# A change to a kernel

A Trainium2 kernel in Tile for eight cores. Each change is traced through the code before it is run; then its result is given, and at the end why.

## The reference

~~~python
import jax, jax.numpy as jnp
from jax import lax
import numpy as np
D_MODEL = 1024
BATCH = 1
SEQ = 512
DEPTH = 2
PLE_DIM = 256
N_MIXERS = 2
N_FOX_LAYERS = (DEPTH + 1) // 2
N_DIL_LAYERS = DEPTH // 2
FOX_HEADS = 16
FOX_HEAD_DIM = D_MODEL // FOX_HEADS
FOX_WIDTH = FOX_HEADS * FOX_HEAD_DIM
FOX_IN = 4 * FOX_WIDTH + FOX_HEADS
QUERY_BLOCK = 128
FORGET_BIAS_CENTER = 2.0
DIL_PATTERN = ((128, 1), (512, 4), (2048, 16))
DIL_GROUPS = len(DIL_PATTERN)
DIL_HEADS_PER_GROUP = 8
DIL_HEAD_DIM = D_MODEL // DIL_HEADS_PER_GROUP
DIL_HEADS = DIL_GROUPS * DIL_HEADS_PER_GROUP
DIL_QKV = DIL_HEADS * DIL_HEAD_DIM
DIL_WIDTH = DIL_HEADS_PER_GROUP * DIL_HEAD_DIM
DIL_IN = 3 * DIL_QKV + DIL_WIDTH
ALIBI_MAX_EXP = 8.0
RMS_EPS = 1e-6
kernel_name = "fox_dilated_hybrid_trunk"
def rms_norm(x, g):
    xf = x.astype(jnp.float32)
    y = xf * lax.rsqrt(jnp.mean(xf * xf, axis=-1, keepdims=True) + RMS_EPS)
    return (y * g.astype(jnp.float32)).astype(x.dtype)
def alibi_slopes(n):
    return 2.0 ** (-ALIBI_MAX_EXP * jnp.arange(1, n + 1, dtype=jnp.float32) / n)
def fox_mixer(h, w_in, b_f, w_out):
    B, S, _ = h.shape
    proj = h @ w_in
    q = proj[..., :FOX_WIDTH].reshape(B, S, FOX_HEADS, FOX_HEAD_DIM)
    k = proj[..., FOX_WIDTH:2 * FOX_WIDTH].reshape(B, S, FOX_HEADS, FOX_HEAD_DIM)
    v = proj[..., 2 * FOX_WIDTH:3 * FOX_WIDTH].reshape(B, S, FOX_HEADS, FOX_HEAD_DIM)
    z = proj[..., 3 * FOX_WIDTH:4 * FOX_WIDTH]
    f_logit = proj[..., 4 * FOX_WIDTH:]
    log_f = jax.nn.log_sigmoid((f_logit + b_f).astype(jnp.float32))
    c = jnp.cumsum(log_f, axis=1)
    nb = S // QUERY_BLOCK
    qb = q.reshape(B, nb, QUERY_BLOCK, FOX_HEADS, FOX_HEAD_DIM).transpose(1, 0, 2, 3, 4)
    cqb = c.reshape(B, nb, QUERY_BLOCK, FOX_HEADS).transpose(1, 0, 3, 2)
    qpos = jnp.arange(S).reshape(nb, QUERY_BLOCK)
    kpos = jnp.arange(S)
    ck = c.transpose(0, 2, 1)
    scale = FOX_HEAD_DIM ** -0.5
    def block(args):
        qi, ci, pi = args
        s = jnp.einsum('bqhd,bkhd->bhqk', qi, k).astype(jnp.float32) * scale
        s = s + ci[..., None] - ck[:, :, None, :]
        s = jnp.where((kpos[None, :] <= pi[:, None])[None, None], s, -jnp.inf)
        pr = jax.nn.softmax(s, axis=-1)
        return jnp.einsum('bhqk,bkhd->bqhd', pr.astype(v.dtype), v)
    o = lax.map(block, (qb, cqb, qpos))
    o = o.transpose(1, 0, 2, 3, 4).reshape(B, S, FOX_WIDTH)
    return (o * jax.nn.silu(z)) @ w_out
def dilated_window_attention(q, k, v, slopes, window, dilation):
    B, S, Hg, hd = q.shape
    L = S // dilation
    nW = window // dilation
    nb = -(-L // nW)
    Lp = nb * nW
    Bd = B * dilation
    def to_blocks(t):
        t = t.reshape(B, L, dilation, Hg, hd).transpose(0, 2, 1, 3, 4).reshape(Bd, L, Hg, hd)
        t = jnp.pad(t, ((0, 0), (0, Lp - L), (0, 0), (0, 0)))
        return t.reshape(Bd, nb, nW, Hg, hd)
    def with_prev(t):
        prev = jnp.pad(t, ((0, 0), (1, 0), (0, 0), (0, 0), (0, 0)))[:, :-1]
        return jnp.concatenate([prev, t], axis=2)
    qb = to_blocks(q)
    kk = with_prev(to_blocks(k))
    vv = with_prev(to_blocks(v))
    i = jnp.arange(nW)[:, None]
    j = jnp.arange(2 * nW)[None, :]
    dist = nW + i - j
    key_pos = (jnp.arange(nb)[:, None, None] - 1) * nW + j[None]
    valid = (dist >= 0)[None] & (dist <= nW)[None] & (key_pos >= 0)
    bias = -slopes.astype(jnp.float32)[:, None, None] * (dist * dilation).astype(jnp.float32)
    scale = hd ** -0.5
    s = jnp.einsum('znqhd,znkhd->znhqk', qb, kk).astype(jnp.float32) * scale + bias[None, None]
    s = jnp.where(valid[None, :, None], s, -jnp.inf)
    lse = jax.nn.logsumexp(s, axis=-1, keepdims=True)
    pr = jnp.exp(s - lse)
    o = jnp.einsum('znhqk,znkhd->znqhd', pr.astype(v.dtype), vv)
    o = o.reshape(Bd, Lp, Hg, hd)[:, :L]
    o = o.reshape(B, dilation, L, Hg, hd).transpose(0, 2, 1, 3, 4).reshape(B, S, Hg, hd)
    lse = lse[..., 0].transpose(0, 1, 3, 2).reshape(Bd, Lp, Hg)[:, :L]
    lse = lse.reshape(B, dilation, L, Hg).transpose(0, 2, 1, 3).reshape(B, S, Hg)
    return o, lse
def dilated_mixer(h, w_in, w_out):
    B, S, _ = h.shape
    proj = h @ w_in
    shp = (B, S, DIL_GROUPS, DIL_HEADS_PER_GROUP, DIL_HEAD_DIM)
    q = proj[..., :DIL_QKV].reshape(shp)
    k = proj[..., DIL_QKV:2 * DIL_QKV].reshape(shp)
    v = proj[..., 2 * DIL_QKV:3 * DIL_QKV].reshape(shp)
    z = proj[..., 3 * DIL_QKV:]
    slopes = alibi_slopes(DIL_HEADS).reshape(DIL_GROUPS, DIL_HEADS_PER_GROUP)
    outs, lses = [], []
    for g, (window, dilation) in enumerate(DIL_PATTERN):
        o, l = dilated_window_attention(q[:, :, g], k[:, :, g], v[:, :, g], slopes[g], window, dilation)
        outs.append(o)
        lses.append(l)
    wts = jax.nn.softmax(jnp.stack(lses), axis=0)
    o = jnp.sum(wts[..., None] * jnp.stack(outs).astype(jnp.float32), axis=0)
    o = o.astype(h.dtype).reshape(B, S, DIL_WIDTH)
    return (o * jax.nn.silu(z)) @ w_out
def setup_float32(seed: int = 0) -> dict:
    key = jax.random.key(0)
    ks = jax.random.split(key, 14)
    f32 = jnp.float32
    nrm = lambda k, shape, fan_in: jax.random.normal(k, shape, f32) * fan_in ** -0.5
    return {
        "x": jax.random.normal(ks[0], (BATCH, SEQ, D_MODEL), f32),
        "p": jax.random.normal(ks[1], (DEPTH, BATCH, SEQ, PLE_DIM), f32),
        "fox_norm": 1.0 + 0.02 * jax.random.normal(ks[2], (N_FOX_LAYERS, D_MODEL), f32),
        "fox_w_in": nrm(ks[3], (N_FOX_LAYERS, D_MODEL, FOX_IN), D_MODEL),
        "fox_b_f": FORGET_BIAS_CENTER + 0.5 * jax.random.normal(ks[4], (N_FOX_LAYERS, FOX_HEADS), f32),
        "fox_w_out": nrm(ks[5], (N_FOX_LAYERS, FOX_WIDTH, D_MODEL), FOX_WIDTH),
        "dil_norm": 1.0 + 0.02 * jax.random.normal(ks[6], (N_DIL_LAYERS, D_MODEL), f32),
        "dil_w_in": nrm(ks[7], (N_DIL_LAYERS, D_MODEL, DIL_IN), D_MODEL),
        "dil_w_out": nrm(ks[8], (N_DIL_LAYERS, DIL_WIDTH, D_MODEL), DIL_WIDTH),
        "ple_w_up": nrm(ks[9], (DEPTH, PLE_DIM, D_MODEL), PLE_DIM),
        "ple_w_gate": nrm(ks[10], (DEPTH, D_MODEL, D_MODEL), D_MODEL),
        "final_norm": 1.0 + 0.02 * jax.random.normal(ks[11], (D_MODEL,), f32),
    }
def reference_float32(x, p, fox_norm, fox_w_in, fox_b_f, fox_w_out, dil_norm, dil_w_in, dil_w_out,
              ple_w_up, ple_w_gate, final_norm):
    h = x
    for i in range(DEPTH):
        j = i // N_MIXERS
        if i % N_MIXERS == 0:
            h = h + fox_mixer(rms_norm(h, fox_norm[j]), fox_w_in[j], fox_b_f[j], fox_w_out[j])
        else:
            h = h + dilated_mixer(rms_norm(h, dil_norm[j]), dil_w_in[j], dil_w_out[j])
        h = h + (p[i] @ ple_w_up[i]) * jax.nn.sigmoid(h @ ple_w_gate[i])
    return rms_norm(h, final_norm)
_drawn_inputs = setup_float32
def setup_float32(seed=0):
    import zlib
    import numpy as np
    out = dict(_drawn_inputs(seed))
    spreads = {}
    factors = {'fox_norm': 7.237, 'dil_norm': 8.0, 'final_norm': 2.831}
    for name, (base, spread) in spreads.items():
        noise = np.random.default_rng([zlib.crc32(name.encode()), seed]).standard_normal(out[name].shape)
        drawn = base * np.exp(spread * noise) if base else spread * noise
        out[name] = __import__('jax').numpy.asarray(drawn.astype(out[name].dtype))
    for name, factor in factors.items():
        out[name] = (out[name] * factor).astype(out[name].dtype)
    return out
def setup_inputs():
    return {k: jnp.asarray(v).astype(jnp.bfloat16) for k, v in setup_float32(0).items()}
def reference(**inputs):
    out = reference_float32(**{k: v.astype(jnp.float32) for k, v in inputs.items()})
    return jax.tree.map(lambda v: v.astype(jnp.bfloat16), out)
~~~

## The kernel

This version passes the check below.

~~~python
import numpy as np
import ml_dtypes
from concourse import mybir
import concourse.bass as bass
from concourse.libnrt import PhysicalAddress
from concourse.replica_groups import get_dma_mask_from_physical, logical_to_physical_core_id
BF = mybir.dt.bfloat16
HF = mybir.dt.float16
F32 = mybir.dt.float32
ACT = mybir.ActivationFunctionType
OP = mybir.AluOpType
ET = mybir.EngineType
GROUPS = [list(range(8))]
EPS = 1e-6
NEG = -1e30
def input_shard_spec():
    return {}
def _dil_bias():
    slopes = 2.0 ** (-8.0 * np.arange(1, 25, dtype=np.float64) / 24.0)
    i = np.arange(128)[:, None]
    j = np.arange(128)[None, :]
    tab = np.zeros((8, 128, 9, 128), np.float32)
    for c in range(8):
        for b in range(7):
            d = 4 * (i - j) + 3 - b
            tab[c, :, b] = np.where((d >= 0) & (d <= 128), -slopes[c] * d, NEG)
        d = 4 * (i - j)
        tab[c, :, 7] = np.where(d >= 0, -slopes[8 + c] * d, NEG)
        tab[c, :, 8] = np.where((d >= 0) & (d % 16 == 0), -slopes[16 + c] * d, NEG)
    return tab.reshape(8 * 128, 9 * 128)
def kernel(tc, ins, outs):
    nc = tc.nc
    out = outs[0]
    eye = np.eye(128, dtype=np.float32)
    tri = np.triu(np.ones((128, 128), np.float32))
    causal = np.where(tri.T > 0, 0.0, NEG)
    cst_b = nc.inline_tensor(np.concatenate([eye, causal, tri], axis=1).astype(ml_dtypes.bfloat16), name="cst_b")
    sel = np.zeros((6, 2, 128), np.float32)
    sel[0:3, 0] = 1.0
    sel[3:6, 1] = 1.0
    cst_s = nc.inline_tensor(sel.reshape(6, 256).astype(ml_dtypes.bfloat16), name="cst_s")
    dil_tab = nc.inline_tensor(_dil_bias(), name="dil_tab")
    def after(dma, gate):
        if gate is not None:
            tc.add_manual_dep(dma.ins, gate.ins.name, mybir.DependencyInfo(mybir.DependencyClass.Sync, mybir.DependencyReason.DATA), reason="keep the DMA queues free for the exchange")
        return dma
    with (
        tc.sbuf_pool(name="sb", bufs=1) as sb,
        tc.sbuf_pool(name="wk", bufs=2) as wk,
        tc.psum_pool(name="pp", bufs=8) as pp,
        tc.manual_schedule(engines={ET.SP, ET.PE, ET.Activation, ET.DVE, ET.Pool}),
    ):
        def bank(shape, dt, name):
            return pp.tile(shape, dt, name=name, tag="bank")
        x = sb.tile([128, 4, 1024], BF, name="x", tag="x")
        xsrc = ins["x"][0].rearrange("(t p) c -> t p c", p=128)
        cb = sb.tile([128, 384], BF, name="cb")
        gl = sb.tile([8, 128], BF, name="gl")
        nc.scalar.dma_start(out=x[:, 0, :], in_=xsrc[0])
        nc.scalar.dma_start(out=cb[:], in_=cst_b[:, :])
        identb, maskb = cb[:, 0:128], cb[:, 128:256]
        nc.scalar.dma_start(out=gl[:], in_=ins["fox_norm"][0].rearrange("(k p) -> k p", p=128))
        pid = nc.sync.partition_id()
        res, half = pid // 2, (pid % 2) * 64
        fsrc = ins["fox_w_in"][0, :, 0:4096].rearrange("(kt p) (s c) -> p kt s c", p=128, c=1024)
        fsrc2 = ins["fox_w_in"][0].rearrange("(kt p) c -> p kt c", p=128)
        wf = [sb.tile([128, 8, 128], BF, name=f"wf{s}") for s in range(4)]
        wff = sb.tile([128, 8, 2], BF, name="wff")
        def load_wf(s):
            nc.sync.dma_start(out=wf[s][:], in_=fsrc[:, :, s, bass.ds(pid * 128, 128)])
        selb = sb.tile([6, 2, 128], BF, name="selb")
        nc.scalar.dma_start(out=selb[:], in_=cst_s[:, :].rearrange("p (h c) -> p h c", h=2))
        load_wf(1)
        for t in range(1, 4):
            nc.sync.dma_start(out=x[:, t, :], in_=xsrc[t])
        nc.sync.dma_start(out=wff[:], in_=fsrc2[:, :, bass.ds(pid * 2 + 4096, 2)])
        bfb = sb.tile([128, 2], BF, name="bfb")
        nc.sync.dma_start(out=bfb[:], in_=ins["fox_b_f"][0:1, bass.ds(pid * 2, 2)].to_broadcast([128, 2]))
        load_wf(0)
        load_wf(2)
        load_wf(3)
        xs = sb.tile([64, 1024], BF, name="xs")
        psh = [sb.tile([64, 256], BF, name=f"psh{i}") for i in range(2)]
        wo, wg, wu = [], [], []
        def load_layer(i, w_out):
            nc.sync.dma_start(out=psh[i][:], in_=ins["p"][i, 0].rearrange("(i r) c -> i r c", r=4)[bass.ds(half, 64), bass.ds(res, 1), :])
            u = sb.tile([128, 2, 1024], BF, name=f"wu{i}", tag="wu")
            nc.sync.dma_start(out=u[:], in_=ins["ple_w_up"][i].rearrange("(kt p) c -> p kt c", p=128))
            a = sb.tile([128, 8, 1024], BF, name=f"wo{i}", tag="wo")
            asrc = w_out[0].rearrange("(kt p) c -> p kt c", p=128)
            g = sb.tile([128, 8, 1024], BF, name=f"wg{i}", tag="wg")
            gsrc = ins["ple_w_gate"][i].rearrange("(kt p) c -> p kt c", p=128)
            for d, s in ((a, asrc), (g, gsrc)):
                for q in range(4):
                    nc.sync.dma_start(out=d[:, 2 * q:2 * q + 2, :], in_=s[:, 2 * q:2 * q + 2, :])
            wo.append(a), wg.append(g), wu.append(u)
        nc.sync.dma_start(out=xs[:], in_=ins["x"][0].rearrange("(i r) c -> i r c", r=4)[bass.ds(half, 64), bass.ds(res, 1), :])
        load_layer(0, ins["fox_w_out"])
        gd = sb.tile([16, 128], BF, name="gd")
        nc.sync.dma_start(out=gd[0:8, :], in_=ins["dil_norm"][0].rearrange("(k p) -> k p", p=128))
        nc.sync.dma_start(out=gd[8:16, :], in_=ins["final_norm"][:].rearrange("(k p) -> k p", p=128))
        wd = sb.tile([128, 10, 8, 128], BF, name="wd")
        dsrc = ins["dil_w_in"][0].rearrange("(kt p) (s c) -> p kt s c", p=128, c=1024)
        def load_wd(s, gate):
            after(nc.sync.dma_start(out=wd[:, s], in_=dsrc[:, :, s, bass.ds(pid * 128, 128)]), gate)
        for s in (0, 3, 1, 4):
            load_wd(s, None)
        mhalf = sb.tile([128, 4], F32, name="mhalf")
        nc.gpsimd.memset(mhalf[:], -0.5)
        onesb = sb.tile([128, 512], BF, name="onesb")
        nc.vector.memset(onesb[:], 1.0)
        warm = sb.tile([128, 1], F32, name="warm")
        nc.scalar.activation(warm[:], mhalf[:, 0:1], ACT.Exp)
        onesf = sb.tile([128, 128], F32, name="onesf")
        nc.gpsimd.memset(onesf[:], 1.0)
        epsf = sb.tile([1, 128], F32, name="epsf")
        nc.gpsimd.memset(epsf[:], 1024 * EPS)
        v_sb = sb.tile([128, 4, 2, 65], HF, name="v_sb")
        nc.gpsimd.memset(v_sb[:, :, :, 64:65], 1.0)
        vd = sb.tile([128, 4, 3, 129], HF, name="vd")
        nc.gpsimd.memset(vd[:, :, :, 128:129], 2.0)
        identf = sb.tile([128, 128], F32, name="identf")
        nc.gpsimd.tensor_copy(identf[:], identb)
        identh = sb.tile([128, 128], HF, name="identh")
        nc.gpsimd.tensor_copy(identh[:], identb)
        def spin(n):
            scr = bank([128, 512], F32, "spin")
            for _ in range(n):
                nc.tensor.matmul(scr[:], lhsT=onesb[:, 0:128], rhs=onesb[:], start=True, stop=True, skip_group_check=True)
        spin(5)
        gp = bank([128, 8], BF, "gps")
        nc.tensor.transpose(gp[:], gl[:], identb[0:8, 0:8])
        gfox32 = sb.tile([128, 8], F32, name="gfox32")
        nc.vector.tensor_copy(gfox32[:], gp[:])
        gsc = sb.tile([128, 8], F32, name="gsc")
        gda = sb.tile([128, 8], F32, name="gda")
        ghi = sb.tile([128, 8], F32, name="ghi")
        glo = sb.tile([128, 8], F32, name="glo")
        nc.vector.tensor_scalar(gsc[:], gfox32[:], 2097153.0, None, OP.mult)
        nc.vector.tensor_tensor(gda[:], gsc[:], gfox32[:], OP.subtract)
        nc.vector.tensor_tensor(ghi[:], gsc[:], gda[:], OP.subtract)
        nc.vector.tensor_tensor(glo[:], gfox32[:], ghi[:], OP.subtract)
        whi = [sb.tile([128, 8, 128], HF, name=f"whi{s}", tag=f"hT{s}") for s in range(2)]
        wlo = [sb.tile([128, 8, 128], HF, name=f"wlo{s}", tag=f"hT{2+s}") for s in range(2)]
        def g_on_pool(dst, src, g, k0, k1):
            nc.gpsimd.tensor_tensor(dst[:, k0:k1], src[:, k0:k1], g[:, k0:k1].unsqueeze(2).to_broadcast([128, k1 - k0, 128]), OP.mult)
        ss = sb.tile([128, 5], F32, name="ss")
        rstd = sb.tile([128, 4], F32, name="rstd")
        msq = sb.tile([128, 4], F32, name="msq")
        hrstd = sb.tile([128, 4], F32, name="hrstd")
        xT = sb.tile([128, 8, 512], BF, name="xT", tag="xT")
        def xtrans(t, j0=0, j1=8):
            tp = bank([128, j1 - j0, 128], BF, "tp")
            for j in range(j0, j1):
                nc.tensor.transpose(tp[:, j - j0, :], x[:, t, 128 * j:128 * j + 128], identb)
            return tp
        kps = bank([128, 512], F32, "kps")
        def kmm(t):
            ts = slice(t * 128, (t + 1) * 128)
            for part in range(2):
                for kt in range(8):
                    nc.tensor.matmul(kps[:, ts], lhsT=(whi, wlo)[part][1][:, kt, :], rhs=xT[:, kt, ts],
                                     start=t == 0 and kt == 0 and part == 0, stop=kt == 7 and part == 1, skip_group_check=True)
        def junk():
            return wk.tile([128, 1024], BF, name="junk", tag="sm", bufs=4)
        tp0 = xtrans(0)
        nc.scalar.activation(junk()[:], x[:, 0, :], ACT.Square, accum_out=ss[:, 0:1])
        nc.vector.tensor_copy(xT[:, :, 0:128], tp0[:])
        spin(1)
        g_on_pool(wlo[1], wf[1], glo, 0, 8)
        for kt in range(8):
            nc.vector.tensor_scalar(whi[1][:, kt, :], wf[1][:, kt, :], ghi[:, kt:kt + 1], None, OP.mult)
        tp1 = xtrans(1)
        nc.scalar.activation(junk()[:], x[:, 1, :], ACT.Square, accum_out=ss[:, 1:2])
        nc.vector.tensor_copy(xT[:, :, 128:256], tp1[:])
        kmm(0)
        tp2 = xtrans(2)
        nc.scalar.activation(junk()[:], x[:, 2, :], ACT.Square, accum_out=ss[:, 2:3])
        nc.vector.tensor_copy(xT[:, :, 256:384], tp2[:])
        kmm(1)
        tp3 = [xtrans(3, 0, 4), xtrans(3, 4, 8)]
        nc.scalar.activation(junk()[:, 0:512], x[:, 3, 0:512], ACT.Square, accum_out=ss[:, 3:4])
        nc.vector.tensor_tensor_reduce(junk()[:, 0:512], x[:, 3, 512:1024], x[:, 3, 512:1024], 1.0, 0.0, OP.mult, OP.add, ss[:, 4:5])
        nc.scalar.copy(xT[:, 0:4, 384:512], tp3[0][:])
        nc.vector.tensor_copy(xT[:, 4:8, 384:512], tp3[1][:])
        nc.vector.tensor_tensor(ss[:, 3:4], ss[:, 3:4], ss[:, 4:5], OP.add)
        nc.vector.tensor_scalar(msq[:], ss[:, 0:4], 1.0 / 1024, EPS, OP.mult, OP.add)
        wfh = sb.tile([128, 8, 2], HF, name="wfh")
        nc.gpsimd.tensor_tensor(wfh[:], wff[:], gfox32[:].unsqueeze(2).to_broadcast([128, 8, 2]), OP.mult)
        nc.gpsimd.tensor_tensor(rstd[:], msq[:], mhalf[:], OP.pow)
        fps = bank([128, 4, 2], F32, "fps")
        kmm(2)
        for t in range(4):
            for kt in range(8):
                nc.tensor.matmul(fps[:, t, :], lhsT=xT[:, kt, t * 128:(t + 1) * 128], rhs=wfh[:, kt, :],
                                 start=t == 0 and kt == 0, stop=kt == 7, skip_group_check=True)
        kmm(3)
        for kt in range(8):
            nc.vector.tensor_scalar(whi[0][:, kt, :], wf[0][:, kt, :], ghi[:, kt:kt + 1], None, OP.mult)
        for kt in range(5):
            nc.scalar.activation(wlo[0][:, kt, :], wf[0][:, kt, :], ACT.Copy, scale=glo[:, kt:kt + 1])
        g_on_pool(wlo[0], wf[0], glo, 5, 8)
        wv = [sb.tile([128, 8, 128], HF, name=f"wvz{s}") for s in range(2)]
        for s in range(2):
            g_on_pool(wv[s], wf[2 + s], gfox32, 0, 8)
        y = sb.tile([128, 4, 2], F32, name="y")
        nc.vector.tensor_tensor(y[:], fps[:], rstd[:].unsqueeze(2).to_broadcast([128, 4, 2]), OP.mult)
        nc.vector.tensor_tensor(y[:], y[:], bfb[:].unsqueeze(1).to_broadcast([128, 4, 2]), OP.add)
        mn = sb.tile([128, 8], F32, name="mn")
        yf = y[:].rearrange("p t h -> p (t h)")
        nc.vector.scalar_tensor_tensor(mn[:], yf, -1.0, yf, OP.mult, OP.min)
        ee = sb.tile([128, 8], F32, name="ee")
        nc.scalar.activation(ee[:], mn[:], ACT.Exp)
        ll = sb.tile([128, 8], F32, name="ll")
        nc.scalar.activation(ll[:], ee[:], ACT.Ln, bias=1.0)
        nc.scalar.activation(warm[:], ll[:, 0:1], ACT.Exp, scale=-1.0)
        lf = sb.tile([128, 4, 2], F32, name="lf")
        l3 = sb.tile([128, 4, 2, 3], BF, name="l3")
        lr = sb.tile([128, 4, 2], F32, name="lr")
        cc_ = sb.tile([128, 4, 2], F32, name="cc_")
        qps = bank([128, 512], F32, "qps")
        def qmm(part, k0, k1):
            for kt in range(k0, k1):
                nc.tensor.matmul(qps[:], lhsT=(whi, wlo)[part][0][:, kt, :], rhs=xT[:, kt, :], start=kt == 0 and part == 0, stop=kt == 7 and part == 1)
        r3 = sb.tile([128, 4, 3], BF, name="r3")
        rr = sb.tile([128, 4], F32, name="rr")
        nc.vector.tensor_copy(r3[:, :, 0], rstd[:])
        nc.vector.tensor_tensor(rr[:], rstd[:], r3[:, :, 0], OP.subtract)
        nc.vector.tensor_copy(r3[:, :, 1], rr[:])
        nc.vector.tensor_tensor(r3[:, :, 2], rr[:], r3[:, :, 1], OP.subtract)
        nc.vector.tensor_scalar(hrstd[:], rstd[:], 0.5, None, OP.mult)
        qmm(0, 0, 4)
        rtp = bank([3, 512], BF, "rtp")
        for t in range(4):
            nc.tensor.transpose(rtp[:, t * 128:(t + 1) * 128], r3[:, t, :], identb)
        rT = sb.tile([3, 512], BF, name="rT")
        nc.vector.tensor_copy(rT[:], rtp[:])
        nc.vector.scalar_tensor_tensor(lf[:].rearrange("p t h -> p (t h)"), yf, 0.0, ll[:], OP.min, OP.subtract)
        nc.vector.tensor_copy(l3[:, :, :, 0], lf[:])
        nc.vector.tensor_tensor(lr[:], lf[:], l3[:, :, :, 0], OP.subtract)
        nc.vector.tensor_copy(l3[:, :, :, 1], lr[:])
        nc.vector.tensor_tensor(l3[:, :, :, 2], lr[:], l3[:, :, :, 1], OP.subtract)
        qmm(0, 4, 8)
        rb_ps = bank([128, 512], F32, "rb")
        nc.tensor.matmul(rb_ps[:], lhsT=onesb[0:3, 0:128], rhs=rT[:], start=True, stop=True)
        cps = bank([128, 4, 2, 3], F32, "cps")
        nc.tensor.matmul(cps[:].rearrange("p t h k -> p (t h k)"), lhsT=cb[:, 256:384], rhs=l3[:].rearrange("p t h k -> p (t h k)"), start=True, stop=False, skip_group_check=True)
        for t in range(3):
            src = l3[:, t].rearrange("p h k -> p (h k)").unsqueeze(1).to_broadcast([128, 3 - t, 6])
            nc.tensor.matmul(cps[:, t + 1:4].rearrange("p t h k -> p t (h k)"), lhsT=onesb[:, 0:128], rhs=src, start=False, stop=t == 2, skip_group_check=True)
        rbc = sb.tile([128, 512], F32, name="rbc")
        nc.vector.tensor_copy(rbc[:], rb_ps[:])
        c3 = sb.tile([128, 4, 2, 3], BF, name="c3")
        cr = sb.tile([128, 4, 2], F32, name="cr")
        nc.vector.tensor_reduce(cc_[:], cps[:], axis=mybir.AxisListType.X, op=OP.add)
        nc.vector.tensor_scalar(c3[:, :, :, 0], cc_[:], -1.0, None, OP.mult)
        nc.vector.scalar_tensor_tensor(cr[:], cc_[:], -1.0, c3[:, :, :, 0], OP.mult, OP.subtract)
        nc.vector.tensor_copy(c3[:, :, :, 1], cr[:])
        nc.vector.tensor_tensor(c3[:, :, :, 2], cr[:], c3[:, :, :, 1], OP.subtract)
        kf = sb.tile([128, 512], F32, name="kf")
        nc.vector.tensor_tensor(kf[:], kps[:], rbc[:], OP.mult)
        qmm(1, 0, 4)
        ctp = bank([6, 512], BF, "ctp")
        for t in range(4):
            nc.tensor.transpose(ctp[:, t * 128:(t + 1) * 128], c3[:, t].rearrange("p h k -> p (h k)"), identb)
        cT = sb.tile([6, 512], BF, name="cT")
        nc.scalar.copy(cT[:], ctp[:])
        qmm(1, 4, 8)
        qf = sb.tile([128, 512], F32, name="qf")
        for cs in (slice(384, 512), slice(0, 384)):
            nc.vector.scalar_tensor_tensor(qf[:, cs], qps[:, cs], 0.125, rbc[:, cs], OP.mult, OP.mult)
        ncb = sb.tile([128, 2, 512], F32, name="ncb", tag="ncb")
        for h in range(2):
            cp = bank([128, 512], F32, "np_")
            nc.tensor.matmul(cp[:], lhsT=selb[:, h, :], rhs=cT[:], start=True, stop=True)
            if h == 0:
                nc.vector.tensor_copy(ncb[:, h, :], cp[:])
            else:
                nc.scalar.copy(ncb[:, h, :], cp[:])
        sz = sb.tile([128, 4, 128], F32, name="sz")
        gated = sb.tile([128, 4, 128], HF, name="gated")
        gT = sb.tile([128, 512], HF, name="gT")
        prs, pTs, sps, vps, ops_, rds = {}, {}, {}, {}, {}, {}
        def vz(t):
            vp = bank([128, 2, 128], F32, "vp")
            for s in range(2):
                for kt in range(8):
                    nc.tensor.matmul(vp[:, s, :], lhsT=xT[:, kt, t * 128:(t + 1) * 128], rhs=wv[s][:, kt, :], start=s == 0 and kt == 0, stop=kt == 7, skip_group_check=True)
            vps[t] = vp
        def vz_out(t):
            vp = vps[t]
            nc.scalar.activation(v_sb[:, t, :, 0:64], vp[:, 0, :].rearrange("p (h d) -> p h d", h=2), ACT.Copy, scale=rstd[:, t:t + 1])
            nc.scalar.activation(sz[:, t, :], vp[:, 1, :], ACT.Tanh, scale=hrstd[:, t:t + 1])
        def vz_gate(t):
            nc.vector.scalar_tensor_tensor(sz[:, t, :], sz[:, t, :], 1.0, vps[t][:, 1, :], OP.add, OP.mult)
            if t < 2:
                nc.gpsimd.tensor_scalar(sz[:, t, :], sz[:, t, :], hrstd[:, t:t + 1], None, OP.mult)
        def scores(t):
            n = 128 * (t + 1)
            sp = [bank([128, 512], F32, "sp") for _ in range(2)]
            for h in range(2):
                hs = slice(64 * h, 64 * h + 64)
                nc.tensor.matmul(sp[h][:, 0:n], lhsT=qf[hs, t * 128:(t + 1) * 128], rhs=kf[hs, 0:n], start=True, stop=False)
            for h in range(2):
                nc.tensor.matmul(sp[h][:, n - 128:n], lhsT=identb, rhs=maskb, start=False, stop=True)
            sps[t] = sp
        def softmax(t):
            n = 128 * (t + 1)
            for h in range(2):
                sm = wk.tile([128, 512], F32, name="sm", tag="sm", bufs=4)
                mx = wk.tile([128, 1], F32, name="mx", bufs=4)
                nc.vector.tensor_tensor_reduce(sm[:, 0:n], sps[t][h][:, 0:n], ncb[:, h, 0:n], -1.0, 3e38, OP.add, OP.min, mx[:])
                pr = wk.tile([128, 512], HF, name="pr", tag="pr", bufs=8)
                nc.scalar.activation(pr[:, 0:n], sm[:, 0:n], ACT.Exp, bias=mx[:], scale=-1.0)
                prs[t, h] = pr
        def ptrans(t, act=False):
            n = 128 * (t + 1)
            pT = wk.tile([128, 2, 512], HF, name="pT", tag="pT", bufs=4)
            for h in range(2):
                tp = bank([128, 512], HF, "tph")
                for b in range(t + 1):
                    nc.tensor.transpose(tp[:, b * 128:(b + 1) * 128], prs[t, h][:, b * 128:(b + 1) * 128], identh[:])
                (nc.scalar.copy if act and h else nc.vector.tensor_copy)(pT[:, h, 0:n], tp[:, 0:n])
            pTs[t] = pT
        def pv(t):
            op = bank([128, 2, 65], F32, "op")
            for h in range(2):
                for b in range(t + 1):
                    nc.tensor.matmul(op[:, h, :], lhsT=pTs[t][:, h, b * 128:(b + 1) * 128], rhs=v_sb[:, b, h, :], start=h == 0 and b == 0, stop=b == t, skip_group_check=True)
            ops_[t] = op
        def gate_r(*ts):
            for t in ts:
                rds[t] = wk.tile([128, 2], F32, name="rd", bufs=4)
                nc.vector.reciprocal(rds[t][:], ops_[t][:, :, 64])
        def gate_s(t):
            nc.vector.tensor_scalar(rds[t][:], rds[t][:], hrstd[:, t:t + 1], None, OP.mult)
        def gate_o(t):
            for h in range(2):
                nc.vector.scalar_tensor_tensor(gated[:, t, 64 * h:64 * h + 64], ops_[t][:, h, 0:64], rds[t][:, h:h + 1], sz[:, t, 64 * h:64 * h + 64], OP.mult, OP.mult)
        def gtrans(t):
            tp = bank([128, 128], HF, "tg")
            nc.tensor.transpose(tp[:], gated[:, t, :], identh[:])
            nc.scalar.copy(gT[:].rearrange("p (r i) -> p r i", r=4)[:, :, 32 * t:32 * t + 32], tp[:].rearrange("p (i r) -> p r i", r=4))
        squ = sb.tile([128, 8, 64], BF, name="squ")
        sqh = sb.tile([128, 8, 64], BF, name="sqh")
        inv0 = sb.tile([128, 1], F32, name="inv0")
        s0 = sb.tile([64, 1], F32, name="s0")
        s0t = bank([128, 512], F32, "s0p")
        s0p = s0t[:, 0:1]
        def colsum(dst, src, n=2, stop=False):
            for h in range(n):
                nc.tensor.matmul(dst[64 * h:64 * h + 64], lhsT=src, rhs=onesb[:, 0:1], start=False, stop=stop, skip_group_check=True)
        HALF = (4, 5)
        PIECES = ((0, 1), (1, 2), (2, 4), (4, 6), (6, 8))
        def tail_pre(i, residual, mid=lambda: None):
            hp = [bank([128, n, 64], F32, "hp") for n in (HALF[i], 8 - HALF[i])]
            residual(hp)
            tp = bank([128, 2, 64], BF, "tpl")
            for kk in range(2):
                nc.tensor.transpose(tp[:, kk, :], psh[i][:, kk * 128:(kk + 1) * 128], identb[0:64, 0:64])
            mid()
            pT = sb.tile([128, 2, 64], BF, name=f"plT{i}")
            nc.vector.tensor_copy(pT[:], tp[:])
            up = bank([128, 8, 64], F32, "up")
            for j in range(8):
                for kk in range(2):
                    nc.tensor.matmul(up[:, j, :], lhsT=wu[i][:, kk, 128 * j:128 * j + 128], rhs=pT[:, kk, :], start=j == 0 and kk == 0, stop=kk == 1, skip_group_check=True)
            ups = sb.tile([128, 8, 64], F32, name="ups")
            if i == 0:
                nc.scalar.activation(squ[:], up[:], ACT.Square)
            nc.vector.tensor_scalar(ups[:], up[:], 0.5, None, OP.mult)
            if i == 0:
                nc.tensor.matmul(s0p, lhsT=epsf[:], rhs=onesf[0:1, 0:1], start=True, stop=False, skip_group_check=True)
                spin(2)
                for kt in range(8):
                    colsum(s0p, squ[:, kt, :])
            return hp, ups
        def tail_post(i, ga, hp, ups, send=None):
            h1b = sb.tile([128, 8, 64], BF, name="h1b")
            n0 = HALF[i]
            gps = [bank([128, n, 64], F32, "gp") for n in (n0, 8 - n0)]
            def gmm(kh, j0, j1):
                for jo in range(j0, j1):
                    for k in range(4 * kh, 4 * kh + 4):
                        nc.tensor.matmul(gps[jo // n0][:, jo % n0, :], lhsT=wg[i][:, k, 128 * jo:128 * jo + 128], rhs=h1b[:, k, :], start=k == 0 and jo % n0 == 0, stop=k == 7, skip_group_check=True)
            for j in range(8):
                for kt in range(8):
                    nc.tensor.matmul(hp[j // n0][:, j % n0, :], lhsT=wo[i][:, kt, 128 * j:128 * j + 128], rhs=ga[:, kt, :], start=False, stop=kt == 7, skip_group_check=True)
                if j == n0 - 1:
                    nc.scalar.copy(h1b[:, 0:n0, :], hp[0][:])
            nc.vector.tensor_copy(h1b[:, n0:8, :], hp[1][:])
            if i == 0:
                nc.scalar.activation(sqh[:, 0:4], h1b[:, 0:4], ACT.Square)
                nc.scalar.activation(sqh[:, 4:8], h1b[:, 4:8], ACT.Square)
                nc.vector.tensor_tensor(sqh[:, 0:4], sqh[:, 0:4], sqh[:, 4:8], OP.add)
                gmm(0, 0, 6)
                gmm(1, 0, 4)
                gmm(0, 6, 8)
                for kt in range(4):
                    colsum(s0p, sqh[:, kt, :], 1, kt == 3)
                gmm(1, 4, 8)
            else:
                gmm(0, 0, 8)
                gmm(1, 0, 8)
            th = sb.tile([128, 8, 64], F32, name="th")
            h2 = sb.tile([128, 8, 64], F32, name=f"h2_{i}")
            sq = sb.tile([128, 8, 64], BF, name="sq")
            sp = bank([128, 1], F32, "ssq")
            nc.tensor.matmul(sp[:], lhsT=epsf[:], rhs=onesf[0:1, 0:1], start=True, stop=False, skip_group_check=True)
            qs = (slice(0, n0), slice(n0, 8))
            rs = sb.tile([128, 1], F32, name="rs")
            ms = sb.tile([128, 1], F32, name="ms")
            def th_(q):
                nc.scalar.activation(th[:, qs[q]], gps[q][:], ACT.Tanh, scale=0.5)
            def up_(q):
                nc.vector.scalar_tensor_tensor(th[:, qs[q]], th[:, qs[q]], 1.0, ups[:, qs[q]], OP.add, OP.mult)
            def h2_(q):
                nc.vector.tensor_tensor(h2[:, qs[q]], th[:, qs[q]], hp[q][:], OP.add)
                nc.scalar.activation(sq[:, qs[q]], h2[:, qs[q]], ACT.Square)
            def ssq(q):
                for j in range(8)[qs[q]]:
                    colsum(sp, sq[:, j, :], 1 if i else 2, j == 7)
            if i == 0:
                m0 = sb.tile([128, 1], F32, name="m0")
                th_(0)
                nc.scalar.copy(m0[0:64], s0p[0:64])
                nc.gpsimd.tensor_tensor(s0[:], m0[0:64], mhalf[0:64, 0:1], OP.pow)
                th_(1)
                for kt in range(4):
                    nc.tensor.matmul(s0p[64:128], lhsT=sqh[:, kt, :], rhs=onesb[:, 0:1], start=False, stop=kt == 3, skip_group_check=True)
                rp = s0t[:, 64:128]
                nc.tensor.matmul(rp, lhsT=s0[:].to_broadcast([64, 128]), rhs=identf[0:64, 0:64], start=False, stop=True, skip_group_check=True)
                spin(6)
                up_(0)
                h2_(0)
                hn = sb.tile([128, 8, 64], HF, name="hn")
                for q, (j0, j1) in enumerate(PIECES):
                    for j in range(j0, j1):
                        nc.vector.scalar_tensor_tensor(hn[:, j], h2[:, j], g32[:, 0, j:j + 1], rp, OP.mult, OP.mult)
                    send(q, hn[:, j0:j1, :].rearrange("p a b -> p (a b)"))
                    if j1 == 4:
                        up_(1)
                        h2_(1)
                nc.scalar.copy(m0[64:128], s0p[64:128])
                nc.vector.reciprocal(inv0[:], m0[:])
                ssq(0)
                return h2, (sp, ms, rs, inv0, ssq)
            hg = sb.tile([128, 8, 64], BF, name="hg")
            th_(0)
            th_(1)
            up_(0)
            up_(1)
            h2_(0)
            h2_(1)
            spin(3)
            ssq(0)
            ssq(1)
            for q in range(2):
                nc.vector.tensor_tensor(hg[:, qs[q]], h2[:, qs[q]], g32[:, i, qs[q]].unsqueeze(2).to_broadcast([128, len(range(8)[qs[q]]), 64]), OP.mult)
            nc.scalar.copy(ms[:], sp[:])
            nc.gpsimd.tensor_tensor(rs[:], ms[:], mhalf[:, 0:1], OP.pow)
            hrow = sb.tile([64, 8, 128], BF, name="hrow")
            tps = [bank([64, n, 128], BF, "tpo") for n in (5, 3)]
            for j in range(8):
                nc.tensor.transpose(tps[j // 5][:, j % 5, :], hg[:, j, :], identb)
            nc.vector.tensor_scalar(hrow[:, 0:5], tps[0][:], rs[0:64], None, OP.mult)
            nc.scalar.activation(hrow[:, 5:8], tps[1][:], ACT.Copy, scale=rs[0:64])
            return None, hrow
        def scale_out(sp, ms, rs, inv0, ssq):
            cown = sb.tile([128, 65], F32, name="cown")
            ssq(1)
            qk(1, 2)
            nc.scalar.copy(ms[:], sp[:])
            nc.gpsimd.tensor_tensor(ms[:], ms[:], inv0[:], OP.mult)
            nc.gpsimd.tensor_tensor(cown[:, 64:65], ms[:], mhalf[:, 0:1], OP.pow)
            cp = bank([128, 64], F32, "cp")
            nc.tensor.matmul(cp[:], lhsT=cown[0:64, 64:65].to_broadcast([64, 128]), rhs=identf[0:64, 0:64], start=True, stop=True)
            nc.scalar.copy(cown[:, 0:64], cp[:])
            return cown
        def a2a(src, name):
            ga = sb.tile([128, 8, 64], HF, name=name)
            with tc.collective(replica_groups=GROUPS, shared_outs=[ga[:]], sems=1) as cc:
                (recv,) = cc.sems
                inc = cc.remote_dma_broadcast_einops(ga[:], src[:].rearrange("p (s f) -> p s f", s=8), remote_sem=recv, rearrange="R p S f -> S p R f")
                cc.wait_inc(recv, inc, acquire=[ga[:]])
            return ga
        def res0(hp):
            for j in range(8):
                nc.tensor.matmul(hp[j // 4][:, j % 4, :], lhsT=xs[:, 128 * j:128 * j + 128], rhs=identb[0:64, 0:64], start=j % 4 == 0, stop=False, skip_group_check=True)
        g32 = sb.tile([128, 2, 8], F32, name="g32")
        scores(3)
        softmax(3)
        scores(0)
        softmax(0)
        scores(1)
        softmax(1)
        scores(2)
        softmax(2)
        vz(0)
        vz_out(0)
        vz(1)
        vz_out(1)
        ptrans(3)
        ptrans(0)
        ptrans(1)
        vz_gate(0)
        vz_gate(1)
        ptrans(2, True)
        vz(2)
        vz_out(2)
        pv(0)
        pv(1)
        gate_r(0, 1)
        gate_o(0)
        gate_o(1)
        vz(3)
        vz_out(3)
        pv(2)
        vz_gate(2)
        gate_r(2)
        gtrans(0)
        gtrans(1)
        gate_s(2)
        pv(3)
        gate_o(2)
        gate_r(3)
        vz_gate(3)
        gate_s(3)
        spin(3)
        gate_o(3)
        gdp = bank([128, 16], BF, "gdp")
        nc.tensor.transpose(gdp[:], gd[:], identb[0:16, 0:16])
        def mid0():
            gtrans(2)
            gtrans(3)
        hp, ups = tail_pre(0, res0, mid0)
        nc.scalar.activation(g32[:].rearrange("p a b -> p (a b)"), gdp[:], ACT.Copy, scale=32.0)
        ga = a2a(gT, "ga0")
        mark = sb.tile([128, 1], F32, name="mark")
        gate = nc.gpsimd.memset(mark[:], 0.0)
        for n, s in enumerate((2, 5, 6)):
            load_wd(s, gate if n == 0 else None)
        hT = [sb.tile([128, 2, 8, 64] if q == 0 else [128, 8, 2, 64], HF, name=f"hT{q}", tag=f"hT{q}") for q in range(4)]
        def hTk(k):
            return hT[0][:, k] if k < 2 else hT[k // 2][:, :, k % 2, :]
        call = sb.tile([128, 8, 65], F32, name="call")
        landing = [hT[0][:, 0], hT[0][:, 1]] + [h[:].rearrange("p r a b -> p r (a b)") for h in hT[1:]] + [call[:]]
        qd = sb.tile([128, 3, 4, 128], HF, name="qd")
        kd = sb.tile([128, 3, 4, 128], HF, name="kd")
        def qk(j0, j1):
            for s in (0, 3, 1, 4, 2, 5):
                for j in range(j0, j1):
                    nc.tensor.matmul(qkp[s][:], lhsT=wd[:, s, j, :], rhs=hTk(j), start=j == 0, stop=j == 7)
        with tc.collective(replica_groups=GROUPS, shared_outs=landing, sems=6) as cc:
            def send(q, src):
                inc = cc.remote_dma_broadcast_einops(landing[q], src, remote_sem=cc.sems[q], repeat="R p f -> S p R f")
                cc.wait_inc(cc.sems[q], inc, acquire=[landing[q]])
            h2, scales = tail_post(0, ga, hp, ups, send)
            qkp = [bank([128, 8, 64], F32, "qkp") for _ in range(6)]
            qk(0, 1)
            send(5, scale_out(*scales)[:])
            gate = nc.gpsimd.memset(mark[:], 1.0)
        fin = [sb.tile([64, 4, 1024], BF, name=f"fin{r}", tag=("x", "xT")[r]) for r in range(2)]
        for f in fin:
            nc.gpsimd.memset(f[:], 0.0)
        for j0, j1 in PIECES[2:]:
            qk(j0, j1)
        ct = sb.tile([128, 2, 4], F32, name="ct")
        call2 = call[:, :, 0:64].rearrange("p (r h) i -> p r h i", h=2)
        for h in range(2):
            hs = slice(64 * h, 64 * h + 64)
            col = call[hs, :, 64].rearrange("p (r h) -> p h r", h=2)[:, h]
            nc.scalar.copy(ct[hs, 0], col)
            nc.scalar.activation(ct[hs, 1], col, ACT.Copy, scale=0.5)
        for n, s in enumerate((7, 8, 9)):
            load_wd(s, gate if n == 0 else None)
        bm = sb.tile([128, 1152], F32, name="bm", tag="ncb")
        nc.sync.dma_start(out=bm[:], in_=dil_tab[bass.ds(pid * 128, 128), :])
        load_layer(1, ins["dil_w_out"])
        for s in (0, 3, 1, 4, 2, 5):
            src = qkp[s][:].rearrange("p (r h) i -> p r h i", h=2)
            if s < 3:
                nc.vector.scalar_tensor_tensor(qd[:, s].rearrange("p r (h i) -> p r h i", h=2), src, float(128.0 ** -0.5), call2, OP.mult, OP.mult)
            else:
                nc.vector.tensor_tensor(kd[:, s - 3].rearrange("p r (h i) -> p r h i", h=2), src, call2, OP.mult)
        szd = sb.tile([128, 4, 128], F32, name="szd")
        gatd = sb.tile([128, 4, 128], HF, name="gatd")
        gTd = sb.tile([128, 512], HF, name="gTd")
        dpr, dpT, dzps, dst_, dops = {}, {}, {}, {}, {}
        def dv(r):
            vp = bank([128, 384], F32, "dvp")
            for k in range(8):
                for h in range(2):
                    nc.tensor.matmul(vp[64 * h:64 * h + 64, :], lhsT=hTk(k)[:, 2 * r + h, :], rhs=wd[:, 6:9, k, :],
                                     start=k == 0, stop=k == 7, skip_group_check=True)
            nc.scalar.activation(vd[:, r, :, 0:128], vp[:].rearrange("p (g d) -> p g d", g=3), ACT.Copy, scale=ct[:, 0, r:r + 1])
        def dz(*rs_):
            zp = bank([128, 2, 128], F32, "dzp")
            for n, r in enumerate(rs_):
                for k in range(8):
                    for h in range(2):
                        nc.tensor.matmul(zp[64 * h:64 * h + 64, n, :], lhsT=hTk(k)[:, 2 * r + h, :], rhs=wd[:, 9, k, :],
                                         start=n == 0 and k == 0, stop=k == 7, skip_group_check=True)
            for n, r in enumerate(rs_):
                nc.scalar.activation(szd[:, r, :], zp[:, n, :], ACT.Tanh, scale=ct[:, 1, r:r + 1])
            dzps[rs_] = zp
        def dzg(*rs_):
            for n, r in enumerate(rs_):
                nc.vector.scalar_tensor_tensor(szd[:, r, :], szd[:, r, :], 1.0, dzps[rs_][:, n, :], OP.add, OP.mult)
                nc.gpsimd.tensor_scalar(szd[:, r, :], szd[:, r, :], ct[:, 0, r:r + 1], None, OP.mult)
        def dscore(r):
            sa = bank([128, 512], F32, "sa")
            nc.tensor.matmul(sa[:], lhsT=qd[:, 0, r, :], rhs=kd[:, 0].rearrange("p r i -> p (r i)"), start=True, stop=True)
            sc = bank([128, 2, 128], F32, "sc")
            for g in (1, 2):
                nc.tensor.matmul(sc[:, g - 1, :], lhsT=qd[:, g, r, :], rhs=kd[:, g, r, :], start=g == 1, stop=True, skip_group_check=True)
            dst_[r] = (sa, sc, wk.tile([128, 768], F32, name="smd", tag="sm", bufs=4), wk.tile([128, 1], F32, name="ma", bufs=4), wk.tile([128, 1], F32, name="mxd", bufs=4))
        def dmax(*rs_):
            for r in rs_:
                sa, sc, sm, ma, mx = dst_[r]
                nc.vector.tensor_tensor_reduce(sm[:, 0:512], sa[:], bm[:, (3 - r) * 128:(7 - r) * 128], -1.0, 3e38, OP.add, OP.min, ma[:])
            for r in rs_:
                sa, sc, sm, ma, mx = dst_[r]
                nc.vector.tensor_tensor_reduce(sm[:, 512:768], sc[:].rearrange("p a b -> p (a b)"), bm[:, 896:1152], -1.0, ma[:], OP.add, OP.min, mx[:])
        def dexp(r):
            sa, sc, sm, ma, mx = dst_[r]
            pr = wk.tile([128, 768], HF, name="prd", tag="pr", bufs=8)
            nc.scalar.activation(pr[:], sm[:], ACT.Exp, bias=mx[:], scale=-1.0)
            dpr[r] = pr
        def dtrans(r, on_act=False):
            tp = bank([128, 6, 128], HF, "tpd")
            for b in range(6):
                nc.tensor.transpose(tp[:, b, :], dpr[r][:, b * 128:(b + 1) * 128], identh[:])
            pT = wk.tile([128, 6, 128], HF, name="pTd", tag="pT", bufs=4)
            (nc.scalar.copy if on_act else nc.vector.tensor_copy)(pT[:], tp[:])
            dpT[r] = pT
        def dpv(r):
            op = bank([128, 129], F32, "opd")
            for b in range(6):
                rhs = vd[:, b, 0, :] if b < 4 else vd[:, r, b - 3, :]
                nc.tensor.matmul(op[:], lhsT=dpT[r][:, b, :], rhs=rhs, start=b == 0, stop=b == 5)
            dops[r] = op
        def dgate(*rs_):
            rds = {}
            for r in rs_:
                rds[r] = wk.tile([128, 1], F32, name="rdd", bufs=4)
                nc.vector.reciprocal(rds[r][:], dops[r][:, 128:129])
            for r in rs_:
                nc.vector.scalar_tensor_tensor(gatd[:, r, :], dops[r][:, 0:128], rds[r][:], szd[:, r, :], OP.mult, OP.mult)
        def dgt(r):
            tp = bank([128, 128], HF, "tgd")
            nc.tensor.transpose(tp[:], gatd[:, r, :], identh[:])
            (nc.vector.tensor_copy if r == 3 else nc.scalar.copy)(gTd[:, r * 128:(r + 1) * 128], tp[:])
        def res1(hp):
            for q in range(2):
                nc.tensor.matmul(hp[q][:].rearrange("p a b -> p (a b)"), lhsT=identf[:], rhs=h2[:, (0, 5)[q]:(5, 8)[q]].rearrange("p a b -> p (a b)"), start=True, stop=False, skip_group_check=True)
                if q == 0:
                    dgt(2)
                    dgt(3)
        dv(0)
        dscore(0)
        dscore(1)
        dmax(0, 1)
        dexp(0)
        dexp(1)
        dv(1)
        dscore(2)
        dscore(3)
        dmax(2, 3)
        dexp(2)
        dexp(3)
        dv(2)
        dz(0, 1)
        dtrans(0)
        dzg(0, 1)
        dtrans(1)
        dv(3)
        dz(2, 3)
        dtrans(2)
        dzg(2, 3)
        dtrans(3, True)
        dpv(0)
        dpv(1)
        dgate(0, 1)
        dpv(2)
        dpv(3)
        dgate(2, 3)
        dgt(0)
        dgt(1)
        hp, ups = tail_pre(1, res1)
        ga = a2a(gTd, "ga1")
        with tc.collective(replica_groups=GROUPS, shared_outs=[f[:] for f in fin], sems=8) as cc:
            _, hrow = tail_post(1, ga, hp, ups)
            src = hrow[:].rearrange("p a b -> p (a b)")
            for arm in tc.SwitchCoreId([ET.Pool]):
                rank = arm.logical % 8
                ends = [logical_to_physical_core_id(arm.logical - rank + r, arm.node_id_4) for r in range(8)]
                masks = [get_dma_mask_from_physical(p, ends[0]) for p in ends]
                to = PhysicalAddress.from_phys(ends[0], node_id=arm.node_id_4)
                cc.remote_dma(fin[rank // 4][:, rank % 4, :], src, remote_sem=cc.sems[rank], pid=to.pnc, routing_id=to.rid, dma_engine_mask=masks[rank])
                if rank == 0:
                    for r in range(8):
                        cc.wait_inc(cc.sems[r], bin(masks[r]).count("1"), acquire=[fin[r // 4][:, r % 4, :]])
        ov = out[0].rearrange("(b i r) c -> i r b c", b=2, r=4)
        nc.sync.dma_start(out=ov[:, 0, 0, :], in_=hrow[:].rearrange("p a b -> p (a b)"))
        for r, eng in ((1, nc.scalar), (4, nc.sync), (5, nc.scalar), (2, nc.gpsimd), (3, nc.sync), (6, nc.scalar), (7, nc.gpsimd)):
            eng.dma_start(out=ov[:, r // 2, r % 2, :], in_=fin[r // 4][:, r % 4, :])
~~~

## The check

Each version is built for the chip and then run in the instruction-level simulator with its race detector on. The run must end, and the outputs must be finite and agree with the reference within bounds. A version can fail by a data race, a semaphore race, a deadlock, NaN or inf, wrong values, a read of memory that it has not written, or a refusal by the build. The simulator fills memory that was never written with NaN and refuses most reads of bytes that still belong to an earlier tile. Tile gives a tile its slot at its first write; tiles of one tag take their slots in the order in which the code first writes them, while other ready work may be reordered; a deadlock over slots is found when the kernel is built.

## Change 1, to the kernel above

~~~diff
--- before.py
+++ after.py
@@ -281,19 +281,24 @@
         gated = sb.tile([128, 4, 128], HF, name="gated")
         gT = sb.tile([128, 512], HF, name="gT")
         prs, pTs, sps, vps, ops_, rds = {}, {}, {}, {}, {}, {}
+        def vz_half(t, s, vp):
+            for kt in range(8):
+                nc.tensor.matmul(vp, lhsT=xT[:, kt, t * 128:(t + 1) * 128], rhs=wv[s][:, kt, :], start=kt == 0 and (s == 0 or t == 3), stop=kt == 7, skip_group_check=True)
         def vz(t):
             vp = bank([128, 2, 128], F32, "vp")
+            vps[t] = vp[:, 0, :], vp[:, 1, :]
             for s in range(2):
-                for kt in range(8):
-                    nc.tensor.matmul(vp[:, s, :], lhsT=xT[:, kt, t * 128:(t + 1) * 128], rhs=wv[s][:, kt, :], start=s == 0 and kt == 0, stop=kt == 7, skip_group_check=True)
-            vps[t] = vp
+                vz_half(t, s, vps[t][s])
+        def v_out(t):
+            nc.scalar.activation(v_sb[:, t, :, 0:64], vps[t][0].rearrange("p (h d) -> p h d", h=2), ACT.Copy, scale=rstd[:, t:t + 1])
+        def z_out(t):
+            nc.scalar.activation(sz[:, t, :], vps[t][1], ACT.Tanh, scale=hrstd[:, t:t + 1])
         def vz_out(t):
-            vp = vps[t]
-            nc.scalar.activation(v_sb[:, t, :, 0:64], vp[:, 0, :].rearrange("p (h d) -> p h d", h=2), ACT.Copy, scale=rstd[:, t:t + 1])
-            nc.scalar.activation(sz[:, t, :], vp[:, 1, :], ACT.Tanh, scale=hrstd[:, t:t + 1])
+            v_out(t)
+            z_out(t)
         def vz_gate(t):
-            nc.vector.scalar_tensor_tensor(sz[:, t, :], sz[:, t, :], 1.0, vps[t][:, 1, :], OP.add, OP.mult)
-            if t < 2:
+            nc.vector.scalar_tensor_tensor(sz[:, t, :], sz[:, t, :], 1.0, vps[t][1], OP.add, OP.mult)
+            if t < 3:
                 nc.gpsimd.tensor_scalar(sz[:, t, :], sz[:, t, :], hrstd[:, t:t + 1], None, OP.mult)
         def scores(t):
             n = 128 * (t + 1)
@@ -400,8 +405,10 @@
                     colsum(s0p, sqh[:, kt, :], 1, kt == 3)
                 gmm(1, 4, 8)
             else:
-                gmm(0, 0, 8)
-                gmm(1, 0, 8)
+                gmm(0, 0, 6)
+                gmm(1, 0, 5)
+                gmm(0, 6, 8)
+                gmm(1, 5, 8)
             th = sb.tile([128, 8, 64], F32, name="th")
             h2 = sb.tile([128, 8, 64], F32, name=f"h2_{i}")
             sq = sb.tile([128, 8, 64], BF, name="sq")
@@ -430,7 +437,7 @@
                     nc.tensor.matmul(s0p[64:128], lhsT=sqh[:, kt, :], rhs=onesb[:, 0:1], start=False, stop=kt == 3, skip_group_check=True)
                 rp = s0t[:, 64:128]
                 nc.tensor.matmul(rp, lhsT=s0[:].to_broadcast([64, 128]), rhs=identf[0:64, 0:64], start=False, stop=True, skip_group_check=True)
-                spin(6)
+                spin(4)
                 up_(0)
                 h2_(0)
                 hn = sb.tile([128, 8, 64], HF, name="hn")
@@ -443,14 +450,13 @@
                         h2_(1)
                 nc.scalar.copy(m0[64:128], s0p[64:128])
                 nc.vector.reciprocal(inv0[:], m0[:])
-                ssq(0)
                 return h2, (sp, ms, rs, inv0, ssq)
             hg = sb.tile([128, 8, 64], BF, name="hg")
             th_(0)
             th_(1)
             up_(0)
+            h2_(0)
             up_(1)
-            h2_(0)
             h2_(1)
             spin(3)
             ssq(0)
@@ -468,6 +474,7 @@
             return None, hrow
         def scale_out(sp, ms, rs, inv0, ssq):
             cown = sb.tile([128, 65], F32, name="cown")
+            ssq(0)
             ssq(1)
             qk(1, 2)
             nc.scalar.copy(ms[:], sp[:])
@@ -513,16 +520,18 @@
         gate_r(0, 1)
         gate_o(0)
         gate_o(1)
-        vz(3)
-        vz_out(3)
+        vps[3] = [bank([128, 128], F32, "vp3") for _ in range(2)]
+        vps[3] = [b[:] for b in vps[3]]
+        vz_half(3, 0, vps[3][0])
+        v_out(3)
         pv(2)
-        vz_gate(2)
         gate_r(2)
+        vz_half(3, 1, vps[3][1])
+        z_out(3)
         gtrans(0)
         gtrans(1)
-        gate_s(2)
+        gate_o(2)
         pv(3)
-        gate_o(2)
         gate_r(3)
         vz_gate(3)
         gate_s(3)
~~~

### Trace

1. The diff, hunk by hunk.
 - Hunk 1: `vz_half` is split out of `vz`, and `v_out` and `z_out` are split out of `vz_out`. `vps[t]` becomes a pair of access patterns. `vz_gate` now multiplies by `hrstd` on Pool for `t < 3` instead of `t < 2`. Touches `sz`, `v_sb` and the `vp` banks.
 - Hunk 2: in `tail_post` for layer 1, `gmm(0,0,8); gmm(1,0,8)` becomes four calls. Touches `gps`.
 - Hunk 3: `spin(6)` becomes `spin(4)`.
 - Hunk 4: `ssq(0)` leaves layer 0 of `tail_post`; in layer 1 `h2_(0)` moves ahead of `up_(1)`. Touches `sp`, `sq`, `th`, `h2`.
 - Hunk 5: `ssq(0)` arrives in `scale_out` ahead of `ssq(1)`.
 - Hunk 6: the issue sequence for fox blocks 2 and 3. `vp3` takes two banks, `vz_gate(2)` and `gate_s(2)` are removed, and `gate_o(2)` moves ahead of `pv(3)`.

2. Accumulation flags of `vz_half`: `start=kt == 0 and (s == 0 or t == 3)`. For t = 0, 1, 2 both halves share one bank, 2 x 128 fp32 = 1 KiB. The start falls only on s = 0, kt = 0, and the s = 1 columns find their bits clear and overwrite. For t = 3 each half has a `[128, 128]` tile in its own bank, so s = 1 needs a start of its own and gets one at kt = 0. The Trainium skill's PSUM page says a `first_mm` write clears bits over the whole 2 KiB bank, which is why the shared bank must have one start; it has one. Last trip kt = 7 sets stop. These groups are sound.

3. Shapes of the new names. `vps[t] = vp[:, 0, :], vp[:, 1, :]` gives two `[128, 128]` patterns. `vps[3] = [b[:] for b in vps[3]]` gives the same. `vps[t][0].rearrange("p (h d) -> p h d", h=2)` fits `v_sb[:, t, :, 0:64]`, 2 x 64. `vz_gate` reads `vps[t][1]`, one PSUM input on VectorE with `sz` in SBUF, a legal pair. Pool touches only `sz` and `hrstd`, both SBUF.

4. Could the extra `vp3` bank jam the eight slots? First writes from block 2 on run vp(2), op(0), op(1), vp3a, op(2), vp3b, tg, tg, op(3). vp(2) is freed by `z_out(2)`, op(0) and op(1) by `gate_o`, vp3a by `v_out(3)`. At `pv(3)` the possible holders are op(2), vp3b, two tg and op(3), five of eight. vp3b is held until `vz_gate(3)` on VectorE, which stands behind `gate_r(3)`, which needs `pv(3)`. `pv(3)` is issued on PE ahead of everything that could reuse vp3b, so no circle forms.

5. Does `pv(3)` still have `v_sb[:, 3]`? `v_out(3)` writes it on ScalarE before `pv(3)` in the code, and the tile dependence is tracked. `pv(2)` reads blocks 0 to 2 only, written by `vz_out(0..2)`.

6. Who writes the gate of block 2? The value wanted is z·sigmoid(z) = (1 + tanh(z/2))·(z/2). For t = 0: `z_out` stores the tanh; `vz_gate(0)` makes (tanh + 1)·zraw, then Pool multiplies by `hrstd`, half the row's rstd. The edited `t < 3` prepares the same for t = 2, and that agrees with dropping `gate_s(2)`, which used to carry the `hrstd` factor into `rds[2]`. So the question is where `vz_gate(2)` is now called.

7. The printed sequence holds `vz_gate(0)` and `vz_gate(1)` after `ptrans(1)`, then `ptrans(2, True)`, `vz(2)`, `vz_out(2)`, `pv(0)`, `pv(1)`. Hunk 6 begins at `gate_r(0, 1)`. Inside it the line `vz_gate(2)` is removed and no line adds it back; only `vz_gate(3)` remains. Could an insertion hide between hunks? The header offsets add up: +5, +2, 0, -1, +1 give +7, and hunk 6 goes from 513 to 520. Nothing is hidden, so `vz_gate(2)` is never called.

8. What `gate_o(2)` then computes: `ops_[2][:, h, 0:64]` times `rds[2]`, the bare reciprocal, times `sz[:, 2]`, which still holds tanh(z/2) from `z_out(2)`. The result is o·tanh(z/2) in place of o·z·sigmoid(z). Every byte is written and ordered (ScalarE writes `sz`, VectorE reads it, tracked), so no race, no unwritten memory and no NaN: tanh is bounded and the softmax sum is positive.

9. Size of the error. `fox_norm` is scaled by 7.237, and the `w_in` columns have unit-norm fan-in, so z has a spread near 7. For z = 7 the true factor is about 6.99 and the computed one about 0.998; for z = -7 the true factor is about -0.006 and the computed one about -0.998. Rows 256 to 383, a quarter of the 512 tokens, get this. `gtrans(2)` puts them in `gT`, the exchange spreads them, and `w_out` adds them to the residual. All 16 heads are hit, since every core runs this code. Later dilated attention passes it on to following rows. The final RMS norm cannot undo an error of differing sign and scale per channel.

10. Layer-1 `gmm`, n0 = 5. `gmm(0,0,6)` starts at jo = 0 in gps[0] and jo = 5 in gps[1]. `gmm(1,0,5)` finishes gps[0]. `gmm(0,6,8)` is jo%5 = 1, 2 with no start, adding onto clear bits. `gmm(1,5,8)` ends gps[1]. First-write order gps[0], gps[1] is kept, and no second start strikes an open group.

11. Moved `ssq(0)`: `sp` is started by the `epsf` matmul in `tail_post`, and `sq[:, 0:4]` is written by `h2_(0)` there. Between lie only `qkp` banks, so `sp`'s bits stay. Live banks: six `qkp` plus `cp` make seven, since `cp` is first written only after `ms` has copied `sp`, and `sp` was already held past `ssq(1)`. `ms` still copies `sp` after both. No slot depends on the move.

12. `h2_(0)` before `up_(1)` works on columns 0:5 against 5:8 of `th`, disjoint. `spin(4)` only writes a scratch bank.

13. Forecast: the build, the order of accesses and the bank slots hold. The missing `vz_gate(2)` leaves the gate of rows 256 to 383 as a bare tanh on every schedule, so the run should end with finite outputs far from the reference.

Verdict before the run: it gives wrong values (chance of passing: 3 in 100).

### Result

The version gave wrong values.

~~~text
AssertionError: relative error 7.543565e-01 > 2e-2
assert 0.754356533838185 < 0.02
~~~

## Trying a fix

Steps 6 to 8 of the trace found this fault: vz_gate(2) is never called, so gate_o(2) multiplies by the bare tanh in sz[:, 2]. That fits the reported relative error of 7.543565e-01 against the bound 2e-2. A repair has to call vz_gate(2) after z_out(2) and ahead of gate_o(2).

~~~diff
--- before.py
+++ after.py
@@ -516,4 +516,5 @@
         vz(2)
         vz_out(2)
+        vz_gate(2)
         pv(0)
         pv(1)
~~~

With the call back, VectorE forms (tanh + 1) times z and Pool multiplies by hrstd once, since gate_s(2) is gone, so block 2 gets its full gate. The call stands after z_out(2) and the vz(2) matmuls, and waits on nothing later in the order. The bank of vp(2) is now freed by vz_gate(2) on VectorE, ahead of gate_r(0, 1), so no circle forms. What remains is a second fault hidden by the wrong values. Chance of passing: 93 in 100.

The patched version passed the check.

The run confirms that the missing call was the only fault the check met, and no second fault showed; the patched version was not run on a chip. The patch cures the fault and keeps the moved `hrstd` factor. By reading, any place between `vz_out(2)` and `gate_o(2)` would serve.

## Why change 1 failed

The deciding rule is the code's own formula: each block needs (tanh + 1)·z from `vz_gate` and `hrstd` exactly once before `gate_o`. Widening `if t < 3` moved only the second factor. Before the change, `vz_gate(2)` stood after `pv(2)` and `gate_s(2)` supplied `hrstd`. A chip would compute the same wrong gate (not run).

The trace in hindsight. Step 7 decided it, by finding `vz_gate(2)` removed and not re-added, with the header offsets as proof that nothing lay hidden; recounted, 5 + 2 + 0 - 1 + 1 = 7 and 513 to 520 agree. Step 8 drew the right consequence. In step 4 the count of five of eight holds; `s0t` is rightly absent, since it gets its slot at its first write, in `tail_pre(0)`, after `pv(3)`. The failing run reached the comparison, so no slot deadlock arose. In the patched version the bank of `vp(2)` is freed by `vz_gate(2)` and no longer by `z_out(2)`, and that order passed too. Step 9's sizes, 6.99 against 0.998 at z = 7, recompute.

Three phrases are wrong without moving the verdict. Step 2 says that the shared bank must have one start. A start clears bits and not data, and the s = 0 group is complete before s = 1 begins, so a second start on s = 1 would do no harm here; it would only while the s = 0 group still had matmuls to add. Step 10 has `gmm(0,6,8)` "adding onto clear bits", where the first write to each such column overwrites. Step 11 says that only `qkp` banks lie between the start of `sp` and `ssq(0)`, where the last `s0t` matmuls and the `spin(4)` bank lie there too; they are other banks, so the bits of `sp` do stay. The patched version carries the `vz_half` starts, the `gmm` split and the moved `ssq(0)` through the check together; no run tested one of them alone. Nothing rested on left-out lines.

To carry over. When a change moves a factor from one helper into another and reshuffles the calls, list for each block every helper call before and after, and check that each block still gets every factor exactly once before its consumer.
